# A change to a kernel

A Trainium2 kernel in Tile. Each change is traced through the code before it is run; then its result is given, and at the end why.

## The inputs

From the reference program:

~~~python
D_MODEL = 2048
BATCH = 1
SEQ = 256
DEPTH = 1
N_MIXERS = 2
EXPAND = 2
BRANCH_WIDTH = EXPAND * D_MODEL
SC_WIDTH = 3
LRU_CONV_WIDTH = 4
LRU_HEAD_DIM = 256
LRU_HEADS = BRANCH_WIDTH // LRU_HEAD_DIM
RGLRU_C = 8.0
N_CONV_LAYERS = (DEPTH + 1) // N_MIXERS
N_LRU_LAYERS = DEPTH // N_MIXERS
EPS = 1e-6
kernel_name = "hybrid_shortconv_rglru_adaln"
_drawn_inputs = setup_inputs
def setup_inputs(seed: int = 0) -> dict:
    key = jax.random.key(seed)
    ks = jax.random.split(key, 24)
    D, E, H, Dh = D_MODEL, BRANCH_WIDTH, LRU_HEADS, LRU_HEAD_DIM
    nA, nB = N_CONV_LAYERS, N_LRU_LAYERS
    f32 = jnp.float32
    n = lambda k, shape, s: jax.random.normal(k, shape, f32) * s
    x = jax.random.normal(ks[0], (BATCH, SEQ, D), f32)
    c = jax.random.normal(ks[1], (BATCH, D), f32)
    norm_g = 1.0 + n(ks[2], (DEPTH, D), 0.02)
    ada_w = n(ks[3], (DEPTH, D, 3 * D), 0.5 * D ** -0.5)
    ada_b = n(ks[4], (DEPTH, 3 * D), 0.02)
    sc_w_in = n(ks[5], (nA, D, 4 * E), D ** -0.5)
    sc_conv_w = n(ks[6], (nA, SC_WIDTH, E), SC_WIDTH ** -0.5)
    sc_w_out = n(ks[7], (nA, E, D), E ** -0.5)
    lru_w_in = n(ks[8], (nB, D, 2 * E), D ** -0.5)
    lru_conv_w = n(ks[9], (nB, LRU_CONV_WIDTH, E), LRU_CONV_WIDTH ** -0.5)
    lru_conv_b = n(ks[10], (nB, E), 0.02)
    lru_w_a = n(ks[11], (nB, H, Dh, Dh), Dh ** -0.5)
    lru_b_a = n(ks[12], (nB, H, Dh), 0.02)
    lru_w_x = n(ks[13], (nB, H, Dh, Dh), Dh ** -0.5)
    lru_b_x = n(ks[14], (nB, H, Dh), 0.02)
    a_pow_c = jax.random.uniform(ks[15], (nB, E), f32, minval=0.9, maxval=0.999)
    a0 = a_pow_c ** (1.0 / RGLRU_C)
    lru_lambda = jnp.log(a0) - jnp.log1p(-a0)
    lru_w_out = n(ks[16], (nB, E, D), E ** -0.5)
    final_g = 1.0 + n(ks[17], (D,), 0.02)
    return {
        "x": x, "c": c, "norm_g": norm_g, "ada_w": ada_w, "ada_b": ada_b,
        "sc_w_in": sc_w_in, "sc_conv_w": sc_conv_w, "sc_w_out": sc_w_out,
        "lru_w_in": lru_w_in, "lru_conv_w": lru_conv_w, "lru_conv_b": lru_conv_b,
        "lru_w_a": lru_w_a, "lru_b_a": lru_b_a, "lru_w_x": lru_w_x, "lru_b_x": lru_b_x,
        "lru_lambda": lru_lambda, "lru_w_out": lru_w_out, "final_g": final_g,
    }
def setup_inputs(seed=0):
    import zlib
    import numpy as np
    out = dict(_drawn_inputs(seed))
    spreads = {}
    factors = {'norm_g': 5.944, 'ada_b': 2.767, 'final_g': 2.829}
    for name, (base, spread) in spreads.items():
        noise = np.random.default_rng([zlib.crc32(name.encode()), seed]).standard_normal(out[name].shape)
        drawn = base * np.exp(spread * noise) if base else spread * noise
        out[name] = __import__('jax').numpy.asarray(drawn.astype(out[name].dtype))
    for name, factor in factors.items():
        out[name] = (out[name] * factor).astype(out[name].dtype)
    return out
~~~

## The kernel

This version passes the check below.

~~~python
from contextlib import ExitStack
import concourse.bass as bass
import concourse.tile as tile
from concourse import mybir
from concourse._compat import with_exitstack
from concourse.masks import make_identity
F32 = mybir.dt.float32
F32R = mybir.dt.float32r
AF = mybir.ActivationFunctionType
ALU = mybir.AluOpType
P = 128
D = 2048
E = 4096
T = 256
KT = D // P
NCT = E // P
TT = T // P
EPS = 1e-6
NS = 12
HALF = 6
GROUPS = [2, 2, 3, 4, 5]
SLOT = 2048
@with_exitstack
def short_conv_layer(ctx: ExitStack, tc: tile.TileContext, x, c, norm_g, ada_w, ada_b, w_in, conv_w, w_out, final_g, out):
    nc = tc.nc
    PSUM = bass.MemoryType.PSUM
    const = ctx.enter_context(tc.tile_pool(name="const", bufs=1))
    wpool = ctx.enter_context(tc.tile_pool(name="wpool", bufs=3))
    psum = ctx.enter_context(tc.tile_pool(name="psum", bufs=6, space=PSUM))
    hpool = ctx.enter_context(tc.tile_pool(name="hpool", bufs=1, side="right"))
    rows1 = const.tile([80, P], F32, tag="rows1", name="rows1")
    rows2 = const.tile([96, P], F32, tag="rows2", name="rows2")
    nc.sync.dma_start(rows1[0:16, :], c.rearrange("o (k p) -> (o k) p", p=P))
    nc.sync.dma_start(rows1[16:32, :], norm_g.rearrange("o (k p) -> (o k) p", p=P))
    nc.sync.dma_start(rows1[32:80, :], ada_b.rearrange("o (k p) -> (o k) p", p=P))
    nc.sync.dma_start(rows2[:, :], conv_w.rearrange("w (k p) -> (w k) p", p=P))
    xt = []
    for t in range(TT):
        xx = wpool.tile([P, SLOT], F32, tag="raw", name=f"x{t}", bufs=5)
        nc.sync.dma_start(xx, x[t * P : (t + 1) * P, :])
        xt.append(xx)
    ident = const.tile([P, P], F32, tag="ident", name="ident")
    make_identity(nc, ident)
    ones = const.tile([P, P], F32, tag="ones", name="ones")
    nc.vector.memset(ones, 1.0)
    eps_t = const.tile([P, 1], F32, tag="eps", name="eps_t")
    nc.vector.memset(eps_t, EPS)
    ssq = const.tile([P, TT], F32, tag="ssq", name="ssq")
    rstd = const.tile([P, TT], F32, tag="rstd", name="rstd")
    for t in range(TT):
        junk = wpool.tile([P, SLOT], F32, tag="raw", name=f"junk{t}", bufs=5)
        nc.scalar.activation(junk, xt[t], AF.Square, accum_out=ssq[:, t : t + 1])
    nc.scalar.activation(rstd, ssq, AF.Sqrt, bias=eps_t, scale=1.0 / D)
    nc.vector.reciprocal(rstd, rstd)
    for t in range(TT):
        nc.vector.tensor_scalar_mul(xt[t], xt[t], rstd[:, t : t + 1])
    vec = const.tile([P, 80], F32, tag="vec", name="vec")
    cw = const.tile([P, 96], F32, tag="cw", name="cw")
    for rows, n, dst in ((rows1, 80, vec), (rows2, 96, cw)):
        tp = psum.tile([P, 512], F32, tag="sm", name="tp_v", bufs=2)
        nc.tensor.transpose(tp[:, :n], rows[:n, :], ident[:n, :n])
        nc.vector.tensor_copy(dst, tp[:, :n])
    sc_ = const.tile([P, KT], F32, tag="silu", name="silu_c")
    nc.scalar.activation(sc_, vec[:, 0:16], AF.Silu)
    gT = vec[:, 16:32]
    b_shift = vec[:, 32:48]
    b_scale = vec[:, 48:64]
    shift = const.tile([P, KT], F32, tag="shift", name="shift")
    scale = const.tile([P, KT], F32, tag="scale", name="scale")
    hT = hpool.tile([P, KT, 2 * T], F32R, tag="big", name="hT")
    n_split = [0]
    def split(raw, n, pool_share=0):
        hi = wpool.tile([P, SLOT], F32R, tag="hi", name="hi")
        lo = wpool.tile([P, SLOT], F32R, tag="lo", name="lo")
        n_split[0] += 1
        eng = nc.gpsimd if pool_share and n_split[0] % pool_share == 0 else nc.vector
        nc.scalar.copy(hi[:, :n], raw[:, :n])
        eng.tensor_tensor(out=lo[:, :n], in0=raw[:, :n], in1=hi[:, :n].bitcast(F32), op=ALU.subtract)
        return hi, lo
    def mm_in(dst, wh, wl, k, first, last, whole_first):
        hh = hT[:, k, 0:T]
        hl = hT[:, k, T : 2 * T]
        nc.tensor.matmul(dst, wh, hh, start=first and whole_first, stop=False, skip_group_check=True)
        nc.tensor.matmul(dst, wh, hl, start=False, stop=False, skip_group_check=True)
        nc.tensor.matmul(dst, wl, hh, start=False, stop=last, skip_group_check=True)
    def conv(ct, u, cv):
        nc.scalar.activation(u, cv, AF.Copy, scale=cw[:, 64 + ct : 65 + ct])
        nc.vector.scalar_tensor_tensor(
            out=u[:, 1:T], in0=cv[:, 0 : T - 1], scalar=cw[:, 32 + ct : 33 + ct], in1=u[:, 1:T], op0=ALU.mult, op1=ALU.add
        )
        nc.vector.scalar_tensor_tensor(
            out=u[:, 2:T], in0=cv[:, 0 : T - 2], scalar=cw[:, ct : ct + 1], in1=u[:, 2:T], op0=ALU.mult, op1=ALU.add
        )
    accp = tc.alloc_tile_pool(name="accp", bufs=1, side="right")
    acc = accp.tile([P, 4, NS, T], F32, tag="acc", name="acc")
    adap = tc.alloc_tile_pool(name="adap", bufs=2)
    k0 = 0
    for g, nk in enumerate(GROUPS):
        w = nk * P
        kk = {2: 8, 3: 4, 4: 4, 5: 2}[nk]
        gv = adap.tile([P, 2, 5 * P], F32, tag="gv", name="gv")
        for part in range(2):
            col = part * D + k0 * P
            for j in range(0, KT, kk):
                at = adap.tile([P, SLOT], F32, tag="at", name="at", bufs=3)
                at3 = at[:, : kk * w].rearrange("p (k f) -> p k f", k=kk)
                nc.sync.dma_start(at3, ada_w[0, j * P : (j + kk) * P, col : col + w].rearrange("(k p) f -> p k f", p=P))
                for i in range(kk):
                    s = sc_[:, j + i : j + i + 1]
                    if j + i == 0:
                        nc.vector.tensor_scalar_mul(gv[:, part, :w], at3[:, i, :], s)
                    else:
                        nc.vector.scalar_tensor_tensor(
                            out=gv[:, part, :w], in0=at3[:, i, :], scalar=s, in1=gv[:, part, :w], op0=ALU.mult, op1=ALU.add
                        )
        ps = psum.tile([P, 512], F32, tag="sm", name="ps_g", bufs=2)
        for part in range(2):
            for i in range(nk):
                j = part * nk + i
                nc.tensor.matmul(ps[:, j : j + 1], gv[:, part, i * P : (i + 1) * P], ones[:, 0:1], start=True, stop=True)
        ks = slice(k0, k0 + nk)
        nc.vector.tensor_tensor(out=shift[:, ks], in0=ps[:, 0:nk], in1=b_shift[:, ks], op=ALU.add)
        nc.vector.tensor_tensor(out=scale[:, ks], in0=ps[:, nk : 2 * nk], in1=b_scale[:, ks], op=ALU.add)
        nc.vector.scalar_tensor_tensor(
            out=scale[:, ks], in0=scale[:, ks], scalar=1.0, in1=gT[:, ks], op0=ALU.add, op1=ALU.mult
        )
        for k in range(k0, k0 + nk):
            tp = psum.tile([P, 512], F32, tag="sm", name="tp_h", bufs=2)
            for t in range(TT):
                nc.tensor.transpose(tp[:, t * P : (t + 1) * P], xt[t][:, k * P : (k + 1) * P], ident)
            hf = const.tile([P, T], F32, tag="hf", name="hf", bufs=2)
            nc.vector.tensor_scalar(
                out=hf, in0=tp[:, :T], scalar1=scale[:, k : k + 1], scalar2=shift[:, k : k + 1], op0=ALU.mult, op1=ALU.add
            )
            nc.scalar.copy(hT[:, k, 0:T], hf)
            nc.vector.tensor_tensor(out=hT[:, k, T : 2 * T], in0=hf, in1=hT[:, k, 0:T].bitcast(F32), op=ALU.subtract)
        for half in range(NS // HALF):
            for q in (1, 2, 3, 0):
                col = q * E + half * HALF * P
                banks = [psum.tile([P, 512], F32, tag="mm", name="mm_s") for _ in range(HALF // 2)]
                for s0 in range(0, nk, 2):
                    sk = min(2, nk - s0)
                    n = sk * HALF * P
                    raw = wpool.tile([P, SLOT], F32, tag="raw", name="raw", bufs=5)
                    r = (k0 + s0) * P
                    nc.sync.dma_start(
                        raw[:, :n].rearrange("p (k f) -> p k f", k=sk),
                        w_in[0, r : r + sk * P, col : col + HALF * P].rearrange("(k p) f -> p k f", p=P),
                    )
                    hi, lo = split(raw, n, 3)
                    for i in range(sk):
                        for m in range(HALF):
                            o = (i * HALF + m) * P
                            dst = banks[m // 2][:, (m % 2) * T : (m % 2 + 1) * T]
                            mm_in(dst, hi[:, o : o + P], lo[:, o : o + P], k0 + s0 + i, s0 + i == 0, s0 + i == nk - 1, m % 2 == 0)
                for b in range(HALF // 2):
                    a = acc[:, q, half * HALF + 2 * b : half * HALF + 2 * b + 2, :].rearrange("p a t -> p (a t)")
                    if g == 0:
                        nc.scalar.copy(a, banks[b])
                    else:
                        nc.vector.tensor_tensor(out=a, in0=banks[b], in1=a, op=ALU.add)
        k0 += nk
    adap.release()
    ysp = ctx.enter_context(tc.tile_pool(name="ysp", bufs=1))
    ys = ysp.tile([P, NS, 2, T], F32R, tag="ys", name="ys")
    for ct in range(0, NS, 2):
        cq, vq, gq, bq = (acc[:, q, ct : ct + 2, :] for q in (1, 2, 3, 0))
        nc.gpsimd.tensor_tensor(out=cq, in0=cq, in1=vq, op=ALU.mult)
        nc.scalar.activation(gq, gq, AF.Silu)
        for j in range(2):
            conv(ct + j, vq[:, j, :], cq[:, j, :])
        nc.gpsimd.tensor_tensor(out=gq, in0=gq, in1=bq, op=ALU.mult)
        nc.vector.tensor_tensor(out=vq, in0=vq, in1=gq, op=ALU.mult)
        nc.scalar.copy(ys[:, ct : ct + 2, 0, :], vq)
        nc.vector.tensor_tensor(
            out=ys[:, ct : ct + 2, 1, :], in0=vq, in1=ys[:, ct : ct + 2, 0, :].bitcast(F32), op=ALU.subtract
        )
    accp.release()
    yrp = ctx.enter_context(tc.tile_pool(name="yrp", bufs=1, side="right"))
    tmp = ctx.enter_context(tc.tile_pool(name="tmp", bufs=1))
    yr = yrp.tile([P, NCT - NS, 2, T], F32R, tag="yr", name="yr")
    gate = yrp.tile([P, D], F32, tag="gate", name="gate")
    nc.sync.dma_start(gate, ada_b[0:1, 2 * D : 3 * D].partition_broadcast(P))
    gate_todo = [(dc, j) for dc in range(4) for j in range(0, KT, 4)]
    gacc = [None]
    def gate_piece():
        if not gate_todo:
            return
        dc, j = gate_todo.pop(0)
        at = wpool.tile([P, SLOT], F32, tag="raw", name="at_g", bufs=5)
        at3 = at.rearrange("p (k f) -> p k f", k=4)
        col = 2 * D + dc * 512
        nc.sync.dma_start(at3, ada_w[0, j * P : (j + 4) * P, col : col + 512].rearrange("(k p) f -> p k f", p=P))
        if j == 0:
            gacc[0] = tmp.tile([P, 512], F32, tag="gacc", name="gacc")
        ga = gacc[0]
        for i in range(4):
            s = sc_[:, j + i : j + i + 1]
            if j + i == 0:
                nc.vector.tensor_scalar_mul(ga, at3[:, i, :], s)
            else:
                nc.vector.scalar_tensor_tensor(out=ga, in0=at3[:, i, :], scalar=s, in1=ga, op0=ALU.mult, op1=ALU.add)
        if j + 4 == KT:
            ps = psum.tile([P, 512], F32, tag="sm", name="ps_gate", bufs=2)
            nc.tensor.matmul(ps, ones, ga, start=True, stop=True)
            gd = gate[:, dc * 512 : (dc + 1) * 512]
            nc.vector.tensor_tensor(out=gd, in0=ps, in1=gd, op=ALU.add)
    KP = 8
    n_piece = 0
    for ct in range(NS, NCT, 2):
        got = {}
        for q in (1, 2, 3, 0):
            bank = psum.tile([P, 512], F32, tag="mm", name="mm_b")
            col = q * E + ct * P
            for kp in range(0, KT, KP):
                raw = wpool.tile([P, SLOT], F32, tag="raw", name="raw", bufs=5)
                nc.sync.dma_start(
                    raw.rearrange("p (k f) -> p k f", k=KP),
                    w_in[0, kp * P : (kp + KP) * P, col : col + 2 * P].rearrange("(k p) f -> p k f", p=P),
                )
                hi, lo = split(raw, SLOT)
                for m in range(2):
                    for i in range(KP):
                        o = (i * 2 + m) * P
                        mm_in(bank[:, m * T : (m + 1) * T], hi[:, o : o + P], lo[:, o : o + P], kp + i, kp + i == 0, kp + i == KT - 1, m == 0)
                n_piece += 1
                if n_piece % 4 == 2:
                    gate_piece()
            if q == 1:
                cv = tmp.tile([P, 2 * T], F32, tag="cv", name="cv", bufs=2)
                nc.scalar.copy(cv, bank)
            elif q == 2:
                nc.vector.tensor_tensor(out=cv, in0=bank, in1=cv, op=ALU.mult)
                u = tmp.tile([P, 2, T], F32, tag="u", name="u")
                for j in range(2):
                    conv(ct + j, u[:, j, :], cv[:, j * T : (j + 1) * T])
            elif q == 3:
                sg = tmp.tile([P, 2, T], F32, tag="sg", name="sg")
                nc.scalar.activation(sg, bank.rearrange("p (a t) -> p a t", a=2), AF.Silu)
                nc.gpsimd.tensor_tensor(out=u, in0=u, in1=sg, op=ALU.mult)
            else:
                y0 = ct - NS
                nc.vector.tensor_tensor(out=u, in0=bank.rearrange("p (a t) -> p a t", a=2), in1=u, op=ALU.mult)
                nc.scalar.copy(yr[:, y0 : y0 + 2, 0, :], u)
                nc.vector.tensor_tensor(
                    out=yr[:, y0 : y0 + 2, 1, :], in0=u, in1=yr[:, y0 : y0 + 2, 0, :].bitcast(F32), op=ALU.subtract
                )
    while gate_todo:
        gate_piece()
    big = hpool.tile([P, 4, D], F32, tag="big", name="big")
    fg = big[:, 2, :]
    for t in range(TT):
        nc.sync.dma_start(big[:, t, :], x[t * P : (t + 1) * P, :])
    nc.sync.dma_start(fg, final_g.rearrange("(o d) -> o d", o=1).partition_broadcast(P))
    fsq = const.tile([P, TT, 4], F32, tag="fsq", name="fsq")
    EP = 4
    for dc in range(4):
        dcs = slice(dc * 512, (dc + 1) * 512)
        po = [psum.tile([P, 512], F32, tag="mm", name="mm_o") for _ in range(TT)]
        for ep in range(0, NCT, EP):
            raw = wpool.tile([P, SLOT], F32, tag="raw", name="raw", bufs=5)
            nc.sync.dma_start(
                raw.rearrange("p (k f) -> p k f", k=EP),
                w_out[0, ep * P : (ep + EP) * P, dcs].rearrange("(k p) f -> p k f", p=P),
            )
            hi, lo = split(raw, SLOT)
            for t in range(TT):
                for i in range(EP):
                    ct = ep + i
                    y = ys[:, ct] if ct < NS else yr[:, ct - NS]
                    yh = y[:, 0, t * P : (t + 1) * P]
                    yl = y[:, 1, t * P : (t + 1) * P]
                    o = slice(i * 512, (i + 1) * 512)
                    nc.tensor.matmul(po[t], yh, hi[:, o], start=ct == 0, stop=False)
                    nc.tensor.matmul(po[t], yh, lo[:, o], start=False, stop=False)
                    nc.tensor.matmul(po[t], yl, hi[:, o], start=False, stop=ct == NCT - 1)
        for t in range(TT):
            r = big[:, t, dcs]
            pr = big[:, 3, (dc % 2) * 1024 + t * 512 : (dc % 2) * 1024 + (t + 1) * 512]
            nc.vector.tensor_tensor(out=pr, in0=po[t], in1=gate[:, dcs], op=ALU.mult)
            nc.vector.tensor_tensor(out=r, in0=r, in1=pr, op=ALU.add)
            nc.scalar.activation(pr, r, AF.Square, accum_out=fsq[:, t, dc : dc + 1])
    for t in range(TT):
        fs = const.tile([P, 1], F32, tag="fs", name="fs", bufs=2)
        nc.vector.reduce_sum(fs, fsq[:, t, :], axis=mybir.AxisListType.X)
        nc.scalar.activation(fs, fs, AF.Sqrt, bias=eps_t, scale=1.0 / D)
        nc.vector.reciprocal(fs, fs)
        for dh in range(2):
            dd = slice(dh * 1024, (dh + 1) * 1024)
            nc.vector.scalar_tensor_tensor(
                out=big[:, t, dd], in0=big[:, t, dd], scalar=fs, in1=fg[:, dd], op0=ALU.mult, op1=ALU.mult
            )
            nc.sync.dma_start(out[t * P : (t + 1) * P, dd], big[:, t, dd])
_INS = ["x", "c", "norm_g", "ada_w", "ada_b", "sc_w_in", "sc_conv_w", "sc_w_out", "final_g"]
def kernel(**inputs):
    import numpy as _np
    import concourse.bacc as _bacc
    from concourse.bass_utils import run_bass_kernel_spmd as _run
    nc = _bacc.Bacc("TRN2", target_bir_lowering=False, num_devices=1)
    arrays, args = {}, []
    for name in _INS:
        a = _np.ascontiguousarray(inputs[name])
        if name in ("x", "sc_conv_w"):
            a = a.reshape(a.shape[1:])
        arrays[f"in_{name}_dram"] = a
        args.append(nc.dram_tensor(f"in_{name}_dram", a.shape, mybir.dt.from_np(a.dtype), kind="ExternalInput").ap())
    args.append(nc.dram_tensor("out_0_dram", (T, D), F32, kind="ExternalOutput").ap())
    with tile.TileContext(nc) as tc:
        short_conv_layer(tc, *args)
    r = _run(nc, [arrays], core_ids=[0])
    return r.results[0]["out_0_dram"].reshape(1, T, D)
~~~

## The check

Each version is built for the chip and then run in the instruction-level simulator with its race detector on. The run must end, and the outputs must be finite and agree with the reference within bounds. A version can fail by a data race, a semaphore race, a deadlock, NaN or inf, wrong values, a read of memory that it has not written, or a refusal by the build. The simulator fills memory that was never written with NaN and refuses most reads of bytes that still belong to an earlier tile. Tile gives a tile its slot at its first write; tiles of one tag take their slots in the order in which the code first writes them, while other ready work may be reordered; a deadlock over slots is found when the kernel is built. The race detector takes semaphore waits and drains, with what follows from them, as order. Queue order serves between TensorE's matmuls and transposes, except in the row-tile case below; on another engine it does not order a compute instruction's write after an earlier compute instruction's read, whatever the distance. It also counts as data races, when nothing orders them, two engines on one PSUM bank and 32-partition quadrant, reads included; two matmuls from different row tiles of one tiling mode into one bank and quadrant; and two Pool instructions in which different Q7 cores both read or both write the same 16 partitions, the cores being counted from each operand's start partition. A wait on an engine's compute instruction covers its earlier compute instructions. Most reads of SBUF or PSUM bytes last written under another tensor's name are refused, padding included.

## Change 1, to the kernel above

~~~diff
--- before.py
+++ after.py
@@ -16,10 +16,39 @@
 NCT = E // P
 TT = T // P
 EPS = 1e-6
-NS = 12
-HALF = 6
-GROUPS = [2, 2, 3, 4, 5]
+CHUNKS = [6, 5, 5]
+NS = sum(CHUNKS)
+ADA = [1, 1, 2, 2, 2, 2, 2, 2, 2]
 SLOT = 2048
+ASLOT = 1024
+QUARTERS = (1, 2, 3, 0)
+def plan():
+    rate = 0.34e6
+    steps, done, ready = [], {}, []
+    load, pe, group = 8.0, 0.0, 0
+    parts = [(ch, q) for ch in range(len(CHUNKS)) for q in QUARTERS]
+    def ada():
+        nonlocal load, group
+        steps.append(("ada", group))
+        load += ADA[group] * 2 * D * P * 4 / rate + 0.3
+        ready.extend([load + 4.0] * ADA[group])
+        group += 1
+    ada()
+    while any(done.get(p, 0) < KT for p in parts):
+        for p in parts:
+            lo = done.get(p, 0)
+            if lo == KT:
+                continue
+            while group < len(ADA) and (len(ready) <= lo or load + ADA[group] * 2 * D * P * 4 / rate < pe - 4.0):
+                ada()
+            pe = max(pe, ready[lo])
+            hi = sum(r <= pe for r in ready)
+            n = (hi - lo) * CHUNKS[p[0]]
+            steps.append(("mm", *p, lo, hi))
+            done[p] = hi
+            load += n * P * P * 4 / rate
+            pe = max(pe, load + 3.0 - n * 0.2) + n * 0.328
+    return steps
 @with_exitstack
 def short_conv_layer(ctx: ExitStack, tc: tile.TileContext, x, c, norm_g, ada_w, ada_b, w_in, conv_w, w_out, final_g, out):
     nc = tc.nc
@@ -28,61 +57,76 @@
     wpool = ctx.enter_context(tc.tile_pool(name="wpool", bufs=3))
     psum = ctx.enter_context(tc.tile_pool(name="psum", bufs=6, space=PSUM))
     hpool = ctx.enter_context(tc.tile_pool(name="hpool", bufs=1, side="right"))
+    def raw_tile(name):
+        return wpool.tile([P, SLOT], F32, tag="raw", name=name, bufs=4)
     rows1 = const.tile([80, P], F32, tag="rows1", name="rows1")
     rows2 = const.tile([96, P], F32, tag="rows2", name="rows2")
     nc.sync.dma_start(rows1[0:16, :], c.rearrange("o (k p) -> (o k) p", p=P))
+    xt = [raw_tile(f"x{t}") for t in range(TT)]
+    for t in range(TT):
+        for dh in range(2):
+            dd = slice(dh * (D // 2), (dh + 1) * (D // 2))
+            nc.sync.dma_start(xt[t][:, dd], x[t * P : (t + 1) * P, dd])
     nc.sync.dma_start(rows1[16:32, :], norm_g.rearrange("o (k p) -> (o k) p", p=P))
     nc.sync.dma_start(rows1[32:80, :], ada_b.rearrange("o (k p) -> (o k) p", p=P))
-    nc.sync.dma_start(rows2[:, :], conv_w.rearrange("w (k p) -> (w k) p", p=P))
-    xt = []
-    for t in range(TT):
-        xx = wpool.tile([P, SLOT], F32, tag="raw", name=f"x{t}", bufs=5)
-        nc.sync.dma_start(xx, x[t * P : (t + 1) * P, :])
-        xt.append(xx)
     ident = const.tile([P, P], F32, tag="ident", name="ident")
     make_identity(nc, ident)
     ones = const.tile([P, P], F32, tag="ones", name="ones")
     nc.vector.memset(ones, 1.0)
     eps_t = const.tile([P, 1], F32, tag="eps", name="eps_t")
     nc.vector.memset(eps_t, EPS)
-    ssq = const.tile([P, TT], F32, tag="ssq", name="ssq")
+    ssq = const.tile([P, 2, TT], F32, tag="ssq", name="ssq")
     rstd = const.tile([P, TT], F32, tag="rstd", name="rstd")
+    junk = wpool.tile([P, SLOT], F32, tag="hi", name="junk")
     for t in range(TT):
-        junk = wpool.tile([P, SLOT], F32, tag="raw", name=f"junk{t}", bufs=5)
-        nc.scalar.activation(junk, xt[t], AF.Square, accum_out=ssq[:, t : t + 1])
-    nc.scalar.activation(rstd, ssq, AF.Sqrt, bias=eps_t, scale=1.0 / D)
+        for dh in range(2):
+            dd = slice(dh * (D // 2), (dh + 1) * (D // 2))
+            nc.scalar.activation(junk[:, dd], xt[t][:, dd], AF.Square, accum_out=ssq[:, dh, t : t + 1])
+    nc.vector.tensor_tensor(out=rstd, in0=ssq[:, 0, :], in1=ssq[:, 1, :], op=ALU.add)
+    nc.scalar.activation(rstd, rstd, AF.Sqrt, bias=eps_t, scale=1.0 / D)
     nc.vector.reciprocal(rstd, rstd)
-    for t in range(TT):
-        nc.vector.tensor_scalar_mul(xt[t], xt[t], rstd[:, t : t + 1])
+    for dh in range(2):
+        dd = slice(dh * (D // 2), (dh + 1) * (D // 2))
+        for t in range(TT):
+            nc.vector.tensor_scalar_mul(xt[t][:, dd], xt[t][:, dd], rstd[:, t : t + 1])
+    hT = hpool.tile([P, KT, 2 * T], F32R, tag="big", name="hT")
+    hh_ = hT[:, :, 0:T]
+    hl_ = hT[:, :, T : 2 * T]
+    x0 = const.tile([P, T], F32, tag="x0", name="x0")
     vec = const.tile([P, 80], F32, tag="vec", name="vec")
     cw = const.tile([P, 96], F32, tag="cw", name="cw")
-    for rows, n, dst in ((rows1, 80, vec), (rows2, 96, cw)):
+    silu_c = const.tile([P, KT], F32, tag="silu", name="silu_c")
+    def turn(rows, n, lo, dst):
         tp = psum.tile([P, 512], F32, tag="sm", name="tp_v", bufs=2)
-        nc.tensor.transpose(tp[:, :n], rows[:n, :], ident[:n, :n])
-        nc.vector.tensor_copy(dst, tp[:, :n])
-    sc_ = const.tile([P, KT], F32, tag="silu", name="silu_c")
-    nc.scalar.activation(sc_, vec[:, 0:16], AF.Silu)
+        nc.tensor.transpose(tp[:, : n - lo], rows[lo:n, :], ident[lo:n, lo:n])
+        nc.vector.tensor_copy(dst, tp[:, : n - lo])
+    turn(rows1, 16, 0, vec[:, 0:16])
+    nc.scalar.activation(silu_c, vec[:, 0:16], AF.Silu)
+    for k in range(0, KT, 2):
+        tp = psum.tile([P, 2, T], F32, tag="sm", name="tp_x", bufs=2)
+        for i in range(2):
+            for t in range(TT):
+                nc.tensor.transpose(tp[:, i, t * P : (t + 1) * P], xt[t][:, (k + i) * P : (k + i + 1) * P], ident)
+        if k == 0:
+            nc.scalar.copy(x0, tp[:, 0, :])
+        nc.scalar.copy(hh_[:, k : k + 2, :], tp)
+        nc.vector.tensor_tensor(
+            out=hl_[:, k : k + 2, :], in0=tp, in1=hh_[:, k : k + 2, :].bitcast(F32), op=ALU.subtract
+        )
+    turn(rows1, 80, 0, vec)
     gT = vec[:, 16:32]
     b_shift = vec[:, 32:48]
     b_scale = vec[:, 48:64]
+    nc.sync.dma_start(rows2[:, :], conv_w.rearrange("w (k p) -> (w k) p", p=P))
+    turn(rows2, 96, 0, cw)
     shift = const.tile([P, KT], F32, tag="shift", name="shift")
     scale = const.tile([P, KT], F32, tag="scale", name="scale")
-    hT = hpool.tile([P, KT, 2 * T], F32R, tag="big", name="hT")
-    n_split = [0]
-    def split(raw, n, pool_share=0):
+    def split(raw, n):
         hi = wpool.tile([P, SLOT], F32R, tag="hi", name="hi")
         lo = wpool.tile([P, SLOT], F32R, tag="lo", name="lo")
-        n_split[0] += 1
-        eng = nc.gpsimd if pool_share and n_split[0] % pool_share == 0 else nc.vector
         nc.scalar.copy(hi[:, :n], raw[:, :n])
-        eng.tensor_tensor(out=lo[:, :n], in0=raw[:, :n], in1=hi[:, :n].bitcast(F32), op=ALU.subtract)
+        nc.vector.tensor_tensor(out=lo[:, :n], in0=raw[:, :n], in1=hi[:, :n].bitcast(F32), op=ALU.subtract)
         return hi, lo
-    def mm_in(dst, wh, wl, k, first, last, whole_first):
-        hh = hT[:, k, 0:T]
-        hl = hT[:, k, T : 2 * T]
-        nc.tensor.matmul(dst, wh, hh, start=first and whole_first, stop=False, skip_group_check=True)
-        nc.tensor.matmul(dst, wh, hl, start=False, stop=False, skip_group_check=True)
-        nc.tensor.matmul(dst, wl, hh, start=False, stop=last, skip_group_check=True)
     def conv(ct, u, cv):
         nc.scalar.activation(u, cv, AF.Copy, scale=cw[:, 64 + ct : 65 + ct])
         nc.vector.scalar_tensor_tensor(
@@ -91,90 +135,107 @@
         nc.vector.scalar_tensor_tensor(
             out=u[:, 2:T], in0=cv[:, 0 : T - 2], scalar=cw[:, ct : ct + 1], in1=u[:, 2:T], op0=ALU.mult, op1=ALU.add
         )
+    def split_y(dst, y):
+        nc.scalar.copy(dst[:, :, 0, :], y)
+        nc.vector.tensor_tensor(out=dst[:, :, 1, :], in0=y, in1=dst[:, :, 0, :].bitcast(F32), op=ALU.subtract)
     accp = tc.alloc_tile_pool(name="accp", bufs=1, side="right")
     acc = accp.tile([P, 4, NS, T], F32, tag="acc", name="acc")
     adap = tc.alloc_tile_pool(name="adap", bufs=2)
-    k0 = 0
-    for g, nk in enumerate(GROUPS):
+    adas = ada_w[0].rearrange("(k p) (s f) -> p k s f", p=P, s=3)
+    def ada_group(k0, nk):
         w = nk * P
-        kk = {2: 8, 3: 4, 4: 4, 5: 2}[nk]
-        gv = adap.tile([P, 2, 5 * P], F32, tag="gv", name="gv")
-        for part in range(2):
-            col = part * D + k0 * P
-            for j in range(0, KT, kk):
-                at = adap.tile([P, SLOT], F32, tag="at", name="at", bufs=3)
-                at3 = at[:, : kk * w].rearrange("p (k f) -> p k f", k=kk)
-                nc.sync.dma_start(at3, ada_w[0, j * P : (j + kk) * P, col : col + w].rearrange("(k p) f -> p k f", p=P))
-                for i in range(kk):
-                    s = sc_[:, j + i : j + i + 1]
-                    if j + i == 0:
-                        nc.vector.tensor_scalar_mul(gv[:, part, :w], at3[:, i, :], s)
-                    else:
-                        nc.vector.scalar_tensor_tensor(
-                            out=gv[:, part, :w], in0=at3[:, i, :], scalar=s, in1=gv[:, part, :w], op0=ALU.mult, op1=ALU.add
-                        )
+        kk = ASLOT // (2 * w)
+        gv = adap.tile([P, 2, 2 * P], F32, tag="gv", name="gv")
+        g2 = gv[:, :, :w]
+        for j in range(0, KT, kk):
+            at = adap.tile([P, ASLOT], F32, tag="at", name="at", bufs=4)
+            at4 = at.rearrange("p (k s f) -> p k s f", k=kk, s=2)
+            for s in range(2):
+                nc.sync.dma_start(at4[:, :, s, :], adas[:, j : j + kk, s, k0 * P : k0 * P + w])
+            for i in range(kk):
+                s = silu_c[:, j + i : j + i + 1]
+                if j + i == 0:
+                    nc.vector.tensor_scalar_mul(g2, at4[:, i], s)
+                else:
+                    nc.vector.scalar_tensor_tensor(out=g2, in0=at4[:, i], scalar=s, in1=g2, op0=ALU.mult, op1=ALU.add)
         ps = psum.tile([P, 512], F32, tag="sm", name="ps_g", bufs=2)
-        for part in range(2):
+        for s in range(2):
             for i in range(nk):
-                j = part * nk + i
-                nc.tensor.matmul(ps[:, j : j + 1], gv[:, part, i * P : (i + 1) * P], ones[:, 0:1], start=True, stop=True)
+                j = s * nk + i
+                nc.tensor.matmul(ps[:, j : j + 1], gv[:, s, i * P : (i + 1) * P], ones[:, 0:1], start=True, stop=True)
         ks = slice(k0, k0 + nk)
+        nc.vector.tensor_tensor(out=scale[:, ks], in0=ps[:, nk : 2 * nk], in1=b_scale[:, ks], op=ALU.add)
         nc.vector.tensor_tensor(out=shift[:, ks], in0=ps[:, 0:nk], in1=b_shift[:, ks], op=ALU.add)
-        nc.vector.tensor_tensor(out=scale[:, ks], in0=ps[:, nk : 2 * nk], in1=b_scale[:, ks], op=ALU.add)
         nc.vector.scalar_tensor_tensor(
             out=scale[:, ks], in0=scale[:, ks], scalar=1.0, in1=gT[:, ks], op0=ALU.add, op1=ALU.mult
         )
         for k in range(k0, k0 + nk):
-            tp = psum.tile([P, 512], F32, tag="sm", name="tp_h", bufs=2)
-            for t in range(TT):
-                nc.tensor.transpose(tp[:, t * P : (t + 1) * P], xt[t][:, k * P : (k + 1) * P], ident)
-            hf = const.tile([P, T], F32, tag="hf", name="hf", bufs=2)
-            nc.vector.tensor_scalar(
-                out=hf, in0=tp[:, :T], scalar1=scale[:, k : k + 1], scalar2=shift[:, k : k + 1], op0=ALU.mult, op1=ALU.add
+            if k == 0:
+                hf = x0
+            else:
+                hf = const.tile([P, T], F32, tag="hf", name="hf", bufs=2)
+                nc.vector.tensor_tensor(out=hf, in0=hh_[:, k].bitcast(F32), in1=hl_[:, k].bitcast(F32), op=ALU.add)
+            nc.scalar.activation(hf, hf, AF.Identity, bias=shift[:, k : k + 1], scale=scale[:, k : k + 1])
+            nc.scalar.copy(hh_[:, k], hf)
+            nc.vector.tensor_tensor(out=hl_[:, k], in0=hf, in1=hh_[:, k].bitcast(F32), op=ALU.subtract)
+    def part(ch, q, k0, k1):
+        n_ct = CHUNKS[ch]
+        ct0 = sum(CHUNKS[:ch])
+        col = q * E + ct0 * P
+        nb = (n_ct + 1) // 2
+        banks = [psum.tile([P, 512], F32, tag="mm", name="mm_s") for _ in range(nb)]
+        step = SLOT // (n_ct * P)
+        for s0 in range(k0, k1, step):
+            sk = min(step, k1 - s0)
+            n = sk * n_ct * P
+            raw = raw_tile("raw_s")
+            nc.sync.dma_start(
+                raw[:, :n].rearrange("p (k f) -> p k f", k=sk),
+                w_in[0, s0 * P : (s0 + sk) * P, col : col + n_ct * P].rearrange("(k p) f -> p k f", p=P),
             )
-            nc.scalar.copy(hT[:, k, 0:T], hf)
-            nc.vector.tensor_tensor(out=hT[:, k, T : 2 * T], in0=hf, in1=hT[:, k, 0:T].bitcast(F32), op=ALU.subtract)
-        for half in range(NS // HALF):
-            for q in (1, 2, 3, 0):
-                col = q * E + half * HALF * P
-                banks = [psum.tile([P, 512], F32, tag="mm", name="mm_s") for _ in range(HALF // 2)]
-                for s0 in range(0, nk, 2):
-                    sk = min(2, nk - s0)
-                    n = sk * HALF * P
-                    raw = wpool.tile([P, SLOT], F32, tag="raw", name="raw", bufs=5)
-                    r = (k0 + s0) * P
-                    nc.sync.dma_start(
-                        raw[:, :n].rearrange("p (k f) -> p k f", k=sk),
-                        w_in[0, r : r + sk * P, col : col + HALF * P].rearrange("(k p) f -> p k f", p=P),
-                    )
-                    hi, lo = split(raw, n, 3)
-                    for i in range(sk):
-                        for m in range(HALF):
-                            o = (i * HALF + m) * P
-                            dst = banks[m // 2][:, (m % 2) * T : (m % 2 + 1) * T]
-                            mm_in(dst, hi[:, o : o + P], lo[:, o : o + P], k0 + s0 + i, s0 + i == 0, s0 + i == nk - 1, m % 2 == 0)
-                for b in range(HALF // 2):
-                    a = acc[:, q, half * HALF + 2 * b : half * HALF + 2 * b + 2, :].rearrange("p a t -> p (a t)")
-                    if g == 0:
-                        nc.scalar.copy(a, banks[b])
-                    else:
-                        nc.vector.tensor_tensor(out=a, in0=banks[b], in1=a, op=ALU.add)
-        k0 += nk
-    adap.release()
-    ysp = ctx.enter_context(tc.tile_pool(name="ysp", bufs=1))
-    ys = ysp.tile([P, NS, 2, T], F32R, tag="ys", name="ys")
-    for ct in range(0, NS, 2):
-        cq, vq, gq, bq = (acc[:, q, ct : ct + 2, :] for q in (1, 2, 3, 0))
-        nc.gpsimd.tensor_tensor(out=cq, in0=cq, in1=vq, op=ALU.mult)
+            hi, lo = split(raw, n)
+            for i in range(sk):
+                k = s0 + i
+                hh, hl = hh_[:, k], hl_[:, k]
+                for m in range(n_ct):
+                    o = slice((i * n_ct + m) * P, (i * n_ct + m + 1) * P)
+                    dst = banks[m // 2][:, (m % 2) * T : (m % 2 + 1) * T]
+                    nc.tensor.matmul(dst, hi[:, o], hh, start=k == k0 and m % 2 == 0, stop=False, skip_group_check=True)
+                    nc.tensor.matmul(dst, hi[:, o], hl, start=False, stop=False, skip_group_check=True)
+                    nc.tensor.matmul(dst, lo[:, o], hh, start=False, stop=k == k1 - 1, skip_group_check=True)
+        for b in range(nb):
+            nm = min(2, n_ct - 2 * b)
+            a = acc[:, q, ct0 + 2 * b : ct0 + 2 * b + nm, :].rearrange("p a t -> p (a t)")
+            if k0 == 0:
+                nc.scalar.copy(a, banks[b][:, : nm * T])
+            else:
+                nc.vector.tensor_tensor(out=a, in0=banks[b][:, : nm * T], in1=a, op=ALU.add)
+    def mixed(ct, n):
+        cq, vq, gq, bq = (acc[:, q, ct : ct + n, :] for q in QUARTERS)
+        nc.vector.tensor_tensor(out=cq, in0=cq, in1=vq, op=ALU.mult)
         nc.scalar.activation(gq, gq, AF.Silu)
-        for j in range(2):
+        for j in range(n):
             conv(ct + j, vq[:, j, :], cq[:, j, :])
-        nc.gpsimd.tensor_tensor(out=gq, in0=gq, in1=bq, op=ALU.mult)
+        nc.vector.tensor_tensor(out=gq, in0=gq, in1=bq, op=ALU.mult)
         nc.vector.tensor_tensor(out=vq, in0=vq, in1=gq, op=ALU.mult)
-        nc.scalar.copy(ys[:, ct : ct + 2, 0, :], vq)
-        nc.vector.tensor_tensor(
-            out=ys[:, ct : ct + 2, 1, :], in0=vq, in1=ys[:, ct : ct + 2, 0, :].bitcast(F32), op=ALU.subtract
-        )
+        split_y(ys[:, ct : ct + n], vq)
+    groups_left = len(ADA)
+    ys = None
+    for step in plan():
+        if step[0] == "ada":
+            g = step[1]
+            ada_group(sum(ADA[:g]), ADA[g])
+            if g == len(ADA) - 1:
+                adap.release()
+                ysp = ctx.enter_context(tc.tile_pool(name="ysp", bufs=1))
+                ys = ysp.tile([P, NS, 2, T], F32R, tag="ys", name="ys")
+        else:
+            _, ch, q, k0, k1 = step
+            part(ch, q, k0, k1)
+            if q == QUARTERS[-1] and k1 == KT:
+                ct0 = sum(CHUNKS[:ch])
+                for ct in range(0, CHUNKS[ch], 2):
+                    mixed(ct0 + ct, min(2, CHUNKS[ch] - ct))
     accp.release()
     yrp = ctx.enter_context(tc.tile_pool(name="yrp", bufs=1, side="right"))
     tmp = ctx.enter_context(tc.tile_pool(name="tmp", bufs=1))
@@ -187,15 +248,14 @@
         if not gate_todo:
             return
         dc, j = gate_todo.pop(0)
-        at = wpool.tile([P, SLOT], F32, tag="raw", name="at_g", bufs=5)
+        at = raw_tile("at_g")
         at3 = at.rearrange("p (k f) -> p k f", k=4)
-        col = 2 * D + dc * 512
-        nc.sync.dma_start(at3, ada_w[0, j * P : (j + 4) * P, col : col + 512].rearrange("(k p) f -> p k f", p=P))
+        nc.sync.dma_start(at3, adas[:, j : j + 4, 2, dc * 512 : (dc + 1) * 512])
         if j == 0:
             gacc[0] = tmp.tile([P, 512], F32, tag="gacc", name="gacc")
         ga = gacc[0]
         for i in range(4):
-            s = sc_[:, j + i : j + i + 1]
+            s = silu_c[:, j + i : j + i + 1]
             if j + i == 0:
                 nc.vector.tensor_scalar_mul(ga, at3[:, i, :], s)
             else:
@@ -208,12 +268,11 @@
     KP = 8
     n_piece = 0
     for ct in range(NS, NCT, 2):
-        got = {}
-        for q in (1, 2, 3, 0):
-            bank = psum.tile([P, 512], F32, tag="mm", name="mm_b")
+        for q in QUARTERS:
+            banks = [psum.tile([P, 2, T], F32, tag="mm", name="mm_b") for _ in range(2)]
             col = q * E + ct * P
             for kp in range(0, KT, KP):
-                raw = wpool.tile([P, SLOT], F32, tag="raw", name="raw", bufs=5)
+                raw = raw_tile("raw")
                 nc.sync.dma_start(
                     raw.rearrange("p (k f) -> p k f", k=KP),
                     w_in[0, kp * P : (kp + KP) * P, col : col + 2 * P].rearrange("(k p) f -> p k f", p=P),
@@ -221,30 +280,32 @@
                 hi, lo = split(raw, SLOT)
                 for m in range(2):
                     for i in range(KP):
-                        o = (i * 2 + m) * P
-                        mm_in(bank[:, m * T : (m + 1) * T], hi[:, o : o + P], lo[:, o : o + P], kp + i, kp + i == 0, kp + i == KT - 1, m == 0)
+                        k = kp + i
+                        o = slice((i * 2 + m) * P, (i * 2 + m + 1) * P)
+                        nc.tensor.matmul(
+                            banks[m].rearrange("p a t -> p (a t)"), hi[:, o], hT[:, k, :], start=k == 0, stop=False, skip_group_check=True
+                        )
+                        nc.tensor.matmul(banks[m][:, 0, :], lo[:, o], hh_[:, k], start=False, stop=k == KT - 1, skip_group_check=True)
                 n_piece += 1
                 if n_piece % 4 == 2:
                     gate_piece()
+            z = tmp.tile([P, 2, T], F32, tag=f"z{q}", name=f"z{q}", bufs=1)
+            for m in range(2):
+                nc.scalar.copy(z[:, m, :], banks[m][:, 1, :])
+                nc.vector.tensor_tensor(out=z[:, m, :], in0=banks[m][:, 0, :], in1=z[:, m, :], op=ALU.add)
             if q == 1:
-                cv = tmp.tile([P, 2 * T], F32, tag="cv", name="cv", bufs=2)
-                nc.scalar.copy(cv, bank)
+                zc = z
             elif q == 2:
-                nc.vector.tensor_tensor(out=cv, in0=bank, in1=cv, op=ALU.mult)
-                u = tmp.tile([P, 2, T], F32, tag="u", name="u")
+                nc.vector.tensor_tensor(out=zc, in0=z, in1=zc, op=ALU.mult)
                 for j in range(2):
-                    conv(ct + j, u[:, j, :], cv[:, j * T : (j + 1) * T])
+                    conv(ct + j, z[:, j, :], zc[:, j, :])
+                u = z
             elif q == 3:
-                sg = tmp.tile([P, 2, T], F32, tag="sg", name="sg")
-                nc.scalar.activation(sg, bank.rearrange("p (a t) -> p a t", a=2), AF.Silu)
-                nc.gpsimd.tensor_tensor(out=u, in0=u, in1=sg, op=ALU.mult)
-            else:
-                y0 = ct - NS
-                nc.vector.tensor_tensor(out=u, in0=bank.rearrange("p (a t) -> p a t", a=2), in1=u, op=ALU.mult)
-                nc.scalar.copy(yr[:, y0 : y0 + 2, 0, :], u)
-                nc.vector.tensor_tensor(
-                    out=yr[:, y0 : y0 + 2, 1, :], in0=u, in1=yr[:, y0 : y0 + 2, 0, :].bitcast(F32), op=ALU.subtract
-                )
+                nc.scalar.activation(z, z, AF.Silu)
+                nc.vector.tensor_tensor(out=u, in0=u, in1=z, op=ALU.mult)
+            else:
+                nc.vector.tensor_tensor(out=u, in0=z, in1=u, op=ALU.mult)
+                split_y(yr[:, ct - NS : ct - NS + 2], u)
     while gate_todo:
         gate_piece()
     big = hpool.tile([P, 4, D], F32, tag="big", name="big")
@@ -254,43 +315,60 @@
     nc.sync.dma_start(fg, final_g.rearrange("(o d) -> o d", o=1).partition_broadcast(P))
     fsq = const.tile([P, TT, 4], F32, tag="fsq", name="fsq")
     EP = 4
-    for dc in range(4):
-        dcs = slice(dc * 512, (dc + 1) * 512)
-        po = [psum.tile([P, 512], F32, tag="mm", name="mm_o") for _ in range(TT)]
-        for ep in range(0, NCT, EP):
-            raw = wpool.tile([P, SLOT], F32, tag="raw", name="raw", bufs=5)
-            nc.sync.dma_start(
-                raw.rearrange("p (k f) -> p k f", k=EP),
-                w_out[0, ep * P : (ep + EP) * P, dcs].rearrange("(k p) f -> p k f", p=P),
-            )
-            hi, lo = split(raw, SLOT)
-            for t in range(TT):
-                for i in range(EP):
-                    ct = ep + i
-                    y = ys[:, ct] if ct < NS else yr[:, ct - NS]
-                    yh = y[:, 0, t * P : (t + 1) * P]
-                    yl = y[:, 1, t * P : (t + 1) * P]
-                    o = slice(i * 512, (i + 1) * 512)
-                    nc.tensor.matmul(po[t], yh, hi[:, o], start=ct == 0, stop=False)
-                    nc.tensor.matmul(po[t], yh, lo[:, o], start=False, stop=False)
-                    nc.tensor.matmul(po[t], yl, hi[:, o], start=False, stop=ct == NCT - 1)
-        for t in range(TT):
-            r = big[:, t, dcs]
-            pr = big[:, 3, (dc % 2) * 1024 + t * 512 : (dc % 2) * 1024 + (t + 1) * 512]
-            nc.vector.tensor_tensor(out=pr, in0=po[t], in1=gate[:, dcs], op=ALU.mult)
-            nc.vector.tensor_tensor(out=r, in0=r, in1=pr, op=ALU.add)
-            nc.scalar.activation(pr, r, AF.Square, accum_out=fsq[:, t, dc : dc + 1])
-    for t in range(TT):
+    LATE = 3
+    def out_mm(po, t, ep, hi, lo):
+        for i in range(EP):
+            ct = ep * EP + i
+            y = ys[:, ct] if ct < NS else yr[:, ct - NS]
+            yh = y[:, 0, t * P : (t + 1) * P]
+            yl = y[:, 1, t * P : (t + 1) * P]
+            o = slice(i * 512, (i + 1) * 512)
+            nc.tensor.matmul(po, yh, hi[:, o], start=ct == 0, stop=False)
+            nc.tensor.matmul(po, yh, lo[:, o], start=False, stop=False)
+            nc.tensor.matmul(po, yl, hi[:, o], start=False, stop=ct == NCT - 1)
+    def finish(t):
         fs = const.tile([P, 1], F32, tag="fs", name="fs", bufs=2)
         nc.vector.reduce_sum(fs, fsq[:, t, :], axis=mybir.AxisListType.X)
         nc.scalar.activation(fs, fs, AF.Sqrt, bias=eps_t, scale=1.0 / D)
         nc.vector.reciprocal(fs, fs)
         for dh in range(2):
             dd = slice(dh * 1024, (dh + 1) * 1024)
-            nc.vector.scalar_tensor_tensor(
-                out=big[:, t, dd], in0=big[:, t, dd], scalar=fs, in1=fg[:, dd], op0=ALU.mult, op1=ALU.mult
+            if dh == 0:
+                nc.scalar.activation(big[:, t, dd], big[:, t, dd], AF.Copy, scale=fs)
+            else:
+                nc.vector.tensor_scalar_mul(big[:, t, dd], big[:, t, dd], fs)
+            nc.sync.dma_start(out[t * P : (t + 1) * P, dd], big[:, t, dd])
+    for dc in range(4):
+        dcs = slice(dc * 512, (dc + 1) * 512)
+        po = [psum.tile([P, 512], F32, tag="mm", name="mm_o") for _ in range(TT)]
+        n_ep = NCT // EP
+        late = []
+        for ep in range(n_ep):
+            raw = raw_tile("raw_o")
+            nc.sync.dma_start(
+                raw.rearrange("p (k f) -> p k f", k=EP),
+                w_out[0, ep * EP * P : (ep + 1) * EP * P, dcs].rearrange("(k p) f -> p k f", p=P),
             )
-            nc.sync.dma_start(out[t * P : (t + 1) * P, dd], big[:, t, dd])
+            hi, lo = split(raw, SLOT)
+            out_mm(po[0], 0, ep, hi, lo)
+            if dc == 3 and ep >= n_ep - LATE:
+                late.append((ep, hi, lo))
+            else:
+                out_mm(po[1], 1, ep, hi, lo)
+        def gated(t):
+            r = big[:, t, dcs]
+            pr = big[:, 3, (dc % 2) * 1024 + t * 512 : (dc % 2) * 1024 + (t + 1) * 512]
+            nc.vector.tensor_tensor(out=pr, in0=po[t], in1=gate[:, dcs], op=ALU.mult)
+            nc.vector.tensor_tensor(out=r, in0=r, in1=pr, op=ALU.add)
+            nc.scalar.activation(pr, r, AF.Square, accum_out=fsq[:, t, dc : dc + 1])
+            nc.vector.tensor_tensor(out=r, in0=r, in1=fg[:, dcs], op=ALU.mult)
+        gated(0)
+        if dc == 3:
+            finish(0)
+        for ep, hi, lo in late:
+            out_mm(po[1], 1, ep, hi, lo)
+        gated(1)
+    finish(1)
 _INS = ["x", "c", "norm_g", "ada_w", "ada_b", "sc_w_in", "sc_conv_w", "sc_w_out", "final_g"]
 def kernel(**inputs):
     import numpy as _np
~~~

### Trace

1. The diff in order.
 - Constants: NS 12 to 16, CHUNKS 6/5/5, ADA groups, ASLOT 1024, and a host-side `plan()`.
 - Head: tag `raw` bufs 5 to 4; x loaded in halves; `ssq` `[P,2,TT]`; `junk` under tag `hi`; new `x0`; all x transposes up front into `hT`; `turn` called three times.
 - `split` always on VectorE; `mm_in` removed; `split_y` added.
 - `acc` `[P,4,16,T]`; `adap` with smaller `gv` and four `at`; `ada_group`, `part`, `mixed`; `ysp` opened inside the plan loop.
 - Tail channels: two `mm` banks per quarter, with `z` tiles.
 - Output: `late` pieces, `finish`, `gated`.

2. Plan, first trips. `ada()` runs once: load = 8 + 2·2048·128·4/0.34e6 + 0.3 ≈ 14.5, and one ready entry at 18.5. For part (0,1), lo = 0 and `len(ready)` = 1, so pe is at least ready[0] and hi is at least 1. No `mm` step is empty. ADA sums to 1+1+7·2 = 16 = KT. A part reaching k1 = 16 needs all 16 ready entries, so the last `ada` step comes before it. Could `mixed` meet `ys = None`? The last `ada` step creates `ys`, and `mixed` requires `k1 == KT`; that closes it.

3. Head. The `xt` tiles take two `raw` slots, and every reader (Square, scaling, transposes) is emitted before the first `raw_s`. Is `rows1` transposed before it is written? `turn(rows1, 16, 0, ...)` reads rows 0:16 only, loaded by the first DMA; the 80-row turn comes after the other two DMAs. `vec[:, 0:16]` is rewritten after the Silu reads it, an overlap Tile tracks. `rows2` is loaded before its turn. `ssq` columns are all written: dh 0/1 by t 0/1.

4. x into `hT`. `tp` is `[P,2,256]` fp32, 2048 bytes, one bank. ScalarE copies to hh, then VectorE subtracts reading hh, so the second PSUM reader follows a data dependency. For k = 0, ScalarE reads the bank twice. Each VectorE operation has one PSUM input. The later `hf` = hh + hl rebuilds x to split precision, Identity applies scale and shift, and hh/hl are rewritten. k = 0 uses `x0`, written once. No wrong value appears here.

5. `ada_group`. w = 128: kk = 1024/256 = 4; w = 256: kk = 2. `at4` fills 4·2·128 = 1024 or 2·2·256 = 1024 elements, the full tile. Both s-halves are loaded before `at4[:, i]` is read. `g2` is `[P,2,w]`, matching it. The gv matmuls write columns 0 to 2nk−1, each as its own group with start; only their data is read later, so cleared bits do no harm. Shift comes from s = 0 and scale from s = 1.

6. `part`. For 6 channels step = 2048/768 = 2 and n ≤ 1536; for 5, step = 2048/640 = 3 and n ≤ 1920. Banks: 3 each, under tag `mm` with 6; `sm` has 2, eight in all. In a bank, m even at k0 issues start, clearing the bank's bits; m odd then overwrites where bits are clear, as the Trainium skill's PSUM page states for disjoint columns of one bank. Is the unwritten half of the fifth channel's bank read? nm = min(2, 5−4) = 1, and the read is `[:, :256]`; closed. `k0 == 0` copies into acc before any add reads it.

7. `mixed` for 6 uses pairs; for 5 it uses 2, 2, 1. The ct range is 0–15, and cw offsets 64+15 stay below 96. Its multiplications moved from Pool to VectorE, a legal engine for SBUF operands.

8. SBUF while `ysp` and `accp` coexist. The lines: `ysp = ctx.enter_context(...)` follows `adap.release()` in the plan loop, while `accp.release()` stands after the loop. Bytes per partition:
 - raw 4·8192 = 32768; hi 3·8192 = 24576; lo 24576; wpool 81920.
 - hT 16·512·4 = 32768.
 - acc 4·16·256·4 = 65536.
 - ys 16·2·256·4 = 32768.
 These sum to 212992.

9. Const on top: rows1, rows2, ident, ones 4·512 = 2048; x0 1024; hf 2·1024 = 2048; vec 320; cw 384; silu, shift, scale 192; eps, ssq, rstd, fsq, fs about 60 before padding. That is about 6076 bytes unpadded, so about 219068 in all. The Trainium skill's SBUF page gives 224 KiB active less 16 KiB descriptor scratch, about 208 KiB usable. The pools without const already reach it; const overshoots by about 6 KB.

10. Does the old kernel contradict that limit? Old wpool 90112 + hT 32768 + acc 49152 + adap (2·5120 + 3·8192 = 34816) = 206848, plus const about 5 KB, about 211.9 KB: just inside that limit. Its tail, with ys 24576, yr 40960, gate 8192, tmp 10240, also gives 206848. The limit is consistent with the passing code. Could the stack reuse adap's room? It does: ys replaces adap, but 32768 exceeds adap's 4096 + 16384 = 20480. With adap the new total is 200704 plus const, which fits; with ys it does not.

11. Remaining places. The tail needs 81920 + 32768 + 32768 + yr 32768 + gate 8192 + tmp 10240 = 198656, which fits. In the tail matmuls, hi·[hh|hl] starts over all 512 columns and lo·hh adds in the first half; `z` = both halves summed, the VectorE read waiting for ScalarE's `z`. `late` holds three hi and three lo in three slots each, with no further `split`; closed. `gated` squares r before multiplying by `fg`, preserving the norm.

12. Forecast: the arithmetic, bank flags and ordering hold where traced. The fault met first is space: acc, ys, hT and wpool together take 212992 bytes, about all that is usable, and const needs about 6 KB more, so the build should refuse the `ysp` allocation on every schedule. The remaining doubt is whether the builder's usable limit is larger than 208 KiB.

Verdict before the run: the build refuses it (chance of passing: 17 in 100).

### Result

The version was refused by the build.

~~~text
ValueError: Not enough space for pool "ysp" with 32 kb per partition, max_allocated=0 in MemoryType.SB. There was 25.78125 kb per partition left
  Pool allocated at kernel.py:230
  line 387, in kernel: short_conv_layer(tc, *args)
~~~

## Trying a fix

Steps 8 and 9 found this: pool "ysp" asks 32 kb, and the message's 25.78125 kb left makes the shortfall 6.21875 kb, about the const overshoot traced. One `raw` slot is 8 kb; three slots close the gap while keeping `NS`, `acc`, `ys` and `late` intact.

~~~diff
--- before.py
+++ after.py
@@ -59,5 +59,5 @@
     hpool = ctx.enter_context(tc.tile_pool(name="hpool", bufs=1, side="right"))
     def raw_tile(name):
-        return wpool.tile([P, SLOT], F32, tag="raw", name=name, bufs=4)
+        return wpool.tile([P, SLOT], F32, tag="raw", name=name, bufs=3)
     rows1 = const.tile([80, P], F32, tag="rows1", name="rows1")
     rows2 = const.tile([96, P], F32, tag="rows2", name="rows2")
~~~

The room for `ysp` rises to 33.78125 kb, leaving 1.78125 kb. With three `raw` slots, the two `xt` tiles still fit, and each later `raw` tile is consumed by its `split` or gate accumulation, so no slot deadlock follows; `late` keeps only `hi` and `lo`. The tail pools need less than this peak. The remaining risk is a fault in the new schedule or matmul order that the refusal hid. Chance of passing: 86 in 100.

The patched version gave wrong values.

~~~text
output 0 (1, 256, 2048): relative error 2.215e-01 (under 2e-2 is asked for); farthest at (0, 144, 1279): -4.355027198791504 for -14.756002426147461
~~~

### A second try, on top of the first

The refusal is gone, so the first cause held; it hid wrong values: 2.215e-01 against 2e-2. `mixed` is guarded by `q == QUARTERS[-1] and k1 == KT`, which assumes that quarters 1, 2 and 3 finished earlier. But `plan()` lets a pass issue `ada` steps midway, and `hi` is counted anew for each part. Recounted, the fifth pass gives (0,1) and (0,2) k 8 to 14; the last `ada` then comes, and (0,3) and (0,0) get 8 to 16. So chunk 0 is mixed with cq and vq two k tiles short, and the last sums come too late. Step 2 checked only `ys`. A repair must mix once all four quarters reach KT; counting them does so for any schedule and leaves the plan alone.

~~~diff
--- before.py
+++ after.py
@@ -220,5 +220,5 @@
         nc.vector.tensor_tensor(out=vq, in0=vq, in1=gq, op=ALU.mult)
         split_y(ys[:, ct : ct + n], vq)
-    groups_left = len(ADA)
+    full = [0] * len(CHUNKS)
     ys = None
     for step in plan():
@@ -233,5 +233,6 @@
             _, ch, q, k0, k1 = step
             part(ch, q, k0, k1)
-            if q == QUARTERS[-1] and k1 == KT:
+            full[ch] += int(k1 == KT)
+            if k1 == KT and full[ch] == len(QUARTERS):
                 ct0 = sum(CHUNKS[:ch])
                 for ct in range(0, CHUNKS[ch], 2):
~~~

Each part reaches KT once, since finished parts are skipped, so the count reaches four once per chunk and `mixed` follows every sum into its `acc` slices. Chunk 0 is now mixed after (0,2) in the sixth pass, still before `accp.release()` and after `ys` exists. No tile or byte is added, so the 1.78125 kb of room stays. A second wrong value elsewhere remains possible, though the tail and output recount correctly. Chance of passing: 92 in 100.

The patched version passed the check.

The first run confirms the space repair: the build got through and the values were compared. The second confirms the chunk count; neither version was run on a chip. The two patches together cure both faults. They give up one `raw` buffer and let chunk 0 be mixed a pass later.

## Why change 1 failed

Pools open at the same time must fit together, with `const`, in the bytes usable per partition, which the Trainium skill's SBUF page gives. Before the change `ysp` overlapped `accp` too, but `NS = 12` kept both small enough.

The second rule: dependencies that follow the traced order make a read wait only for the writes that stand before it. An accumulator may be consumed once every contribution to it stands earlier in the program. A last quarter that is complete proves nothing of its siblings when each part's range is set by its own readiness. Adds placed after `mixed` are ordered behind its accesses, so there is no race, only wrong values. Before the change, the mixing loop stood after the whole `GROUPS` loop, and all four quarters took the same k range in each group.

On a chip. The build refuses this version, so no program exists and nothing reaches a chip.

The trace in hindsight. The forecast was right about the refusal, and steps 8 and 9 decided it. One phrase is false: step 4 calls `x0` "written once", but `hf = x0` makes the Identity activation write it a second time, in place; the forecast does not rest on it.

The result leaves no sign of a larger limit: 25.78125 KiB left fits 208 KiB usable with about 6 KB of `const`.

Step 12's "the arithmetic, bank flags and ordering hold where traced" covered too little. Step 2 tested that `ys` exists before `mixed`, but not whether the other quarters of that chunk are complete. The run after the space repair showed that they are not.

Step 6 took the starting matmul to run first in its bank without naming what orders it. Tile adds nothing beyond queue order between two TensorE accesses to one bank of one tile. The patched version passed without an explicit edge there, so the runs show no fault from it.

To carry over. When a change enlarges a pool, or moves where one is opened or released, add up in bytes every pool live at each pool's opening, with `const` and its padding, and follow where the older pool is released; compare the sum with the 208 KiB usable per partition. When a computed schedule splits accumulation into parts, check that the consumer's condition covers every part, not just the last in loop order.
